# A change to a kernel

A Trainium2 kernel in raw Bass. Each change is traced through the code before it is run; then its result is given, and at the end why.

## The inputs

From the reference program:

~~~python
D_MODEL = 1024
BATCH = 1
SEQ = 256
DEPTH = 2
N_A_LAYERS = DEPTH // 2
N_B_LAYERS = DEPTH - N_A_LAYERS
NSA_HEADS = 16
NSA_KV_HEADS = 4
NSA_GROUP = NSA_HEADS // NSA_KV_HEADS
HEAD_DIM = 64
CMP_BLOCK = 32
CMP_STRIDE = 16
SEL_BLOCK = 64
SEL_TOP_N = 16
WINDOW = 512
PHI_HIDDEN = 256
NSA_Q_W = NSA_HEADS * HEAD_DIM
NSA_KV_W = NSA_KV_HEADS * HEAD_DIM
NSA_IN_W = NSA_Q_W + 6 * NSA_KV_W + 3 * NSA_HEADS
DIFF_HEADS = 8
DIFF_QK_DIM = 64
DIFF_V_DIM = 128
DIFF_Q_W = DIFF_HEADS * 2 * DIFF_QK_DIM
DIFF_V_W = DIFF_HEADS * DIFF_V_DIM
ROT_DIM = HEAD_DIM // 4
ROPE_THETA = 500000.0
FFN_DIM = 2752
CONV_WIDTH = 3
Q_BLOCK = 128
EPS = 1e-6
NEG = -1e30
FORCE = 1e4
kernel_name = "yoco_nsa_diffattn_convglu_trunk"
_drawn_inputs = setup_inputs
def setup_inputs(seed: int = 0) -> dict:
    key = jax.random.key(seed)
    ks = jax.random.split(key, 24)
    f32 = jnp.float32
    def nrm(k, shape, fan):
        return jax.random.normal(k, shape, f32) * (fan ** -0.5)
    def gain(k, shape):
        return 1.0 + 0.02 * jax.random.normal(k, shape, f32)
    NA, NB = N_A_LAYERS, N_B_LAYERS
    return {
        "x": jax.random.normal(ks[0], (BATCH, SEQ, D_MODEL), f32),
        "attn_norm_g": gain(ks[1], (DEPTH, D_MODEL)),
        "ffn_norm_g": gain(ks[2], (DEPTH, D_MODEL)),
        "nsa_w_in": nrm(ks[3], (NA, D_MODEL, NSA_IN_W), D_MODEL),
        "nsa_w_out": nrm(ks[4], (NA, NSA_Q_W, D_MODEL), NSA_Q_W),
        "nsa_phi_pe": 0.1 * jax.random.normal(ks[5], (NA, 2, CMP_BLOCK, HEAD_DIM), f32),
        "nsa_phi_w1": nrm(ks[6], (NA, 2, CMP_BLOCK * HEAD_DIM, PHI_HIDDEN), CMP_BLOCK * HEAD_DIM),
        "nsa_phi_b1": 0.02 * jax.random.normal(ks[7], (NA, 2, PHI_HIDDEN), f32),
        "nsa_phi_w2": nrm(ks[8], (NA, 2, PHI_HIDDEN, HEAD_DIM), PHI_HIDDEN),
        "kv_norm_g": gain(ks[9], (D_MODEL,)),
        "kv_w": nrm(ks[10], (D_MODEL, DIFF_Q_W + DIFF_V_W), D_MODEL),
        "diff_w_q": nrm(ks[11], (NB, D_MODEL, DIFF_Q_W), D_MODEL),
        "diff_lambda": 0.1 * jax.random.normal(ks[12], (NB, 4, DIFF_QK_DIM), f32),
        "diff_subln_g": gain(ks[13], (NB, DIFF_V_DIM)),
        "diff_w_out": nrm(ks[14], (NB, DIFF_V_W, D_MODEL), DIFF_V_W),
        "ffn_w_in": nrm(ks[15], (DEPTH, D_MODEL, 2 * FFN_DIM), D_MODEL),
        "ffn_conv_w": nrm(ks[16], (DEPTH, CONV_WIDTH, 2 * FFN_DIM), CONV_WIDTH),
        "ffn_conv_b": 0.02 * jax.random.normal(ks[17], (DEPTH, 2 * FFN_DIM), f32),
        "ffn_w_out": nrm(ks[18], (DEPTH, FFN_DIM, D_MODEL), FFN_DIM),
        "final_norm_g": gain(ks[19], (D_MODEL,)),
    }
def setup_inputs(seed=0):
    import zlib
    import numpy as np
    out = dict(_drawn_inputs(seed))
    spreads = {}
    factors = {'attn_norm_g': 3.997,
     'nsa_phi_b1': 5.357,
     'kv_norm_g': 4.29,
     'diff_subln_g': 22.225,
     'final_norm_g': 8.031,
     'ffn_norm_g': 2.855,
     'ffn_conv_b': 3.061}
    for name, (base, spread) in spreads.items():
        noise = np.random.default_rng([zlib.crc32(name.encode()), seed]).standard_normal(out[name].shape)
        drawn = base * np.exp(spread * noise) if base else spread * noise
        out[name] = jnp.asarray(drawn.astype(out[name].dtype))
    for name, factor in factors.items():
        out[name] = (out[name] * factor).astype(out[name].dtype)
    return out
~~~

## The kernel

This version passes the check below. Parts that the changes do not touch are left out, as marked.

~~~python
import math
from contextlib import ExitStack
import numpy as np
import concourse.bass as bass
from concourse import mybir
F32 = mybir.dt.float32
F32R = mybir.dt.float32r
BF16 = mybir.dt.bfloat16
I32 = mybir.dt.int32
ALU = mybir.AluOpType
ACT = mybir.ActivationFunctionType
AX = mybir.AxisListType
P = 128
D, S = 1024, 256
TT = S // P
# ... lines 16 to 23 left out
FFN = 2752
NJ = -(-FFN // P)
LAM_INIT = 0.8 - 0.6 * math.exp(-0.3)
LAM_OUT = 1 - LAM_INIT
EPS = 1e-6
# ... lines 29 to 31 left out
GROUPS = [("cmp", 2 * KV_W), ("q", 6 * HD), ("q", 5 * HD), ("q", 5 * HD + 3 * HEADS), ("k", 2 * KV_W), ("v", 2 * KV_W)]
Q_HEAD0 = [0, 0, 6, 11]
Q_HEADS = [0, 6, 5, 5]
NG = len(GROUPS)
# ... lines 36 to 41 left out
C_KV, N_KV = C_F0 + NJ, 8
# ... lines 43 to 45 left out
C_END = C_F1 + NJ
# ... lines 47 to 57 left out
NCOL = O_B1 + 2 * PHI
def width_of(s):
    return 4 * GROUPS[s // 2][1] if s < N_A else W
def stage_of(s):
    return s if s < C_WO else s + N_PHI
def is_ffn(s):
# ... lines 64 to 72 stand in the diff
hid_pre hid_z hid_z2 hid_w hid_y hid_t hid_ready hidT_bank hidT_ready kcmp_bank kcmp_ready vcmp_bank vcmp_ready
cmp_scores cmp_masked cmp_max cmp_shift cmp_exp cmp_sum cmp_recip cmp_gate cmp_valid cmp_p cmpT_bank cmpT_ready
scores smax negmax probs recip factor scaled_p pT_bank pT_act pT_dve oT_bank oT_act oT_hi oT_lo
x_new u_bank conv0 gate1 val1 gate2 val2 silu prod a_hi a_lo
dk_bank dk_act dk_dve dq_bank dq_done dv_done
# ... lines 78 to 85 stand in the diff
        sem = {n: ctx.enter_context(nc.semaphore(n)) for n in SEMS}
        stage_full = [sem["stage0_full"], sem["stage1_full"]]
        stage_out_full = [sem["stage_out0_full"], sem["stage_out1_full"]]
        x = sb("x", [P, TT, D])
        cols = sb("cols", [P, NCOL])
        ident = sb("ident", [P, P])
        identb = sb("identb", [P, P], BF16)
# ... lines 93 to 97 left out
        wout_hi = sb("wout_hi", [P, 2, D], F32R)
        wout_lo = sb("wout_lo", [P, 2, D], F32R)
# ... lines 100 to 113 left out
        stat = sb("stat", [P, 660])
# ... lines 115 to 142 left out
        vcmp = tokB_flat.rearrange("p (h d) -> p h d", h=HEADS)
        xs = tokB_flat.rearrange("p (t c) -> p t c", t=TT)
        o_tok = tokB_flat.rearrange("p (t h d) -> p t h d", t=TT, h=DH)
        final_g = tokA_flat[:, 0:D]
        vals_nsa = vals[:, :, :].rearrange("p t (y g u d) -> p t y g u d", y=2, g=KVH, u=2)
# ... lines 148 to 153 stand in the diff
        den = stat[:, 136:200].rearrange("p (u c) -> p u c", c=4)
        rec = stat[:, 200:264].rearrange("p (u c) -> p u c", c=4)
        fac = stat[:, 264:328].rearrange("p (u c) -> p u c", c=4)
        cmx = stat[:, 328:360].rearrange("p (t h) -> p t h", t=TT)
        csum = stat[:, 360:392].rearrange("p (t h) -> p t h", t=TT)
        crec = stat[:, 392:424].rearrange("p (t h) -> p t h", t=TT)
        cfac = stat[:, 424:456].rearrange("p (t h) -> p t h", t=TT)
        gz = stat[:, 456:552].rearrange("p (t c) -> p t c", t=TT)
        lam2 = stat[:, 552:554]
        lame = stat[:, 554:556]
        neg_lam = stat[:, 556:557]
        sq_sub = stat[:, 560:576]
        ms_sub = stat[:, 576:592]
        rstd_sub = stat[:, 592:608]
        newton_sub = stat[:, 628:644]
# ... lines 169 to 178 left out
        def _(sp):
            for t in range(TT):
                sp.dma_start(x[:, t, :], a_x[t]).then_inc(sem["x_in"], 16)
            sp.dma_start(ident[:, :], a_ident).then_inc(sem["ident_in"], 16)
            sp.dma_start(cols[:, 0:O_PE], a_cols[:, 0:O_PE]).then_inc(sem["gains_in"], 16)
            def load(n, dst, src, prev_s, prev_phi):
                if prev_s is not None:
                    sp.wait_ge(sem["in_lo"], prev_s + 1)
                if prev_phi is not None:
                    sp.wait_ge(sem["phi_used"], prev_phi + 1)
                sp.dma_start(dst, src).then_inc(stage_full[n % 2], 16)
            def load_main(s, src, width):
                n = stage_of(s)
                prev_phi = n - 2 - N_A if C_WO <= s < C_WO + 2 else None
                prev_s = s - 2 if s >= 2 and prev_phi is None else None
                load(n, stage[:, n % 2, 0:width], src, prev_s, prev_phi)
            for s in range(N_A):
                w4 = width_of(s)
# ... lines 197 to 203 stand in the diff
            for i in range(N_WO):
                load_main(C_WO + i, a_wo[i], W)
            ffn_in = a_ffn_in.rearrange("l j p c -> (l j) p c")
            ffn_out = a_ffn_out.rearrange("l j p c -> (l j) p c")
            def load_ffn(layer, first):
                f0 = layer * NJ
                for j in range(2):
                    load_main(first + j, a_ffn_in[layer, j], W)
                    if layer:
                        sp.wait_ge(sem["conv_params"], f0 + j - 1)
                    sp.dma_start(stage_out[:, j, :], a_ffn_out[layer, j]).then_inc(stage_out_full[j], 16)
                with sp.Fori(f0, f0 + NJ - 3, 2) as n:
                    for b in range(2):
                        sp.wait_ge(sem["in_lo"], n + (first - f0 + b + 1))
                        sp.dma_start(stage[:, b, :], ffn_in[2 + b:][n]).then_inc(stage_full[b], 16)
                        sp.wait_ge(sem["conv_params"], n + (b + 1))
                        sp.dma_start(stage_out[:, b, :], ffn_out[2 + b:][n]).then_inc(stage_out_full[b], 16)
            load_ffn(0, C_F0)
            for i in range(N_KV):
                load_main(C_KV + i, a_kv[i], W)
            for i in range(N_DQ):
                load_main(C_DQ + i, a_dq[i], W)
            for i in range(N_DO):
                load_main(C_DO + i, a_do[i], W)
            sp.wait_ge(sem["dk_bank"], 4)
# ... lines 229 to 235 stand in the diff
        def _(pe_):
            mm = pe_.matmul
            cmask2 = cmask[:, :].unsqueeze(1).to_broadcast([P, 2, P])
            def three(out, xh, xl, wh, wl, start, stop):
                mm(out, xh, wh, start=start, stop=False)
# ... lines 241 to 245 left out
            def xT(inst, src, waits):
                for b in range(4):
                    waits(b)
                    for kk in range(2):
                        for t in range(TT):
                            k = 2 * b + kk
                            last = pe_.transpose(free_banks[b][:, (kk * TT + t) * P:(kk * TT + t + 1) * P],
                                                 src[:, t, k * P:(k + 1) * P], ident[:, :])
                    last.then_inc(sem["xT_bank"], 1)
            def project(s0, h_hi, h_lo, out, width, k_tiles, h_waits=None, between=None):
                for half in range(2):
# ... lines 257 to 260 left out
                    for k in range(k_tiles):
                        kk = half * k_tiles + k
                        if h_waits is not None:
                            pe_.wait_ge(sem["xT_hi"], h_waits + kk + 1)
                            pe_.wait_ge(sem["xT_lo"], h_waits + kk + 1)
# ... lines 266 to 268 left out
                    last.then_inc(sem["in_used"], 1)
                    if half == 0 and between is not None:
                        between()
            def out_project(s0, h_hi, h_lo, h_waits, per_chunk, between=None):
                for c in range(4):
# ... lines 274 to 277 left out
                    for t in range(TT):
# ... lines 279 to 284 left out
                        if c == 3 and t == 0:
                            last.then_inc(sem["y0_ready"], 1)
                    last.then_inc(sem["in_used"], 1)
                    if between is not None:
                        between(c)
            def ffn(layer, first):
                f0 = layer * NJ
                def up(j, b, h_waits=None):
# ... lines 293 to 295 left out
                    for g in range(2):
                        for k in range(KT):
                            if h_waits is not None and g == 0:
                                pe_.wait_ge(sem["xT_hi"], h_waits + max(k + 1, 2))
                                pe_.wait_ge(sem["xT_lo"], h_waits + max(k + 1, 2))
# ... lines 301 to 307 left out
                    last.then_inc(sem["in_used"], 1)
                def down(j, b, start, stop):
                    pe_.wait_ge(sem["a_lo"], j + (f0 + 1))
                    pe_.wait_ge(sem["out_lo"], j + (f0 + 1))
                    for t in range(TT):
# ... lines 313 to 315 left out
                        if stop and t == 0:
                            last.then_inc(sem["y0_ready"], 1)
                    last.then_inc(sem["out_used"], 1)
# ... lines 319 to 328 left out
            pe_.wait_ge(sem["ident_in"], 16)
# ... lines 330 to 344 left out
            def wait_x(b):
                if b == 0:
                    pe_.wait_ge(sem["x_in"], 16 * TT)
            xT(0, x, wait_x)
            for g, (kind, width) in enumerate(GROUPS):
# ... lines 350 to 354 left out
                if g == 1:
                    pe_.wait_ge(sem["proj_act"], 1)
                    perm = ident[:, :].rearrange("p (u r) -> p r u", r=2)
# ... lines 358 to 368 left out
            for pr in range(2):
                pe_.wait_ge(sem["qT_act"], 4)
                pe_.wait_ge(sem["qT_dve"], 4)
                for y in range(2):
                    for t in range(TT):
                        last = pe_.transpose(psT[:, pr, (y * TT + t) * P:(y * TT + t + 1) * P],
                                             k_tok[:, t, 4 * y + 2 * pr:4 * y + 2 * pr + 2, :].rearrange("p h d -> p (h d)"), ident[:, :])
# ... lines 376 to 382 stand in the diff
                g, t, m2 = UNITS[u]
                m, nk = 2 * g + m2, (t + 1) * P
                if u < 2:
                    pe_.wait_ge(sem["proj_act"], NG - 1 + u)
                    pe_.wait_ge(sem["proj_dve"], NG - 1 + u)
# ... lines 388 to 390 left out
                for e in range(2):
# ... lines 392 to 394 left out
                    last = mm(bank[:, :, t * P:nk], identb[:, :], cmask2, start=False, stop=True)
# ... lines 396 to 433 left out
            for v in range(2):
                for half in range(2):
# ... lines 436 to 441 left out
                    last.then_inc(sem["phi_used"], 1)
# ... lines 443 to 487 left out
            def wait_scaled(n):
                def f(b):
                    pe_.wait_ge(sem["scaled_dve" if b < 2 else "scaled_act"], TT * n)
                return f
            xT(1, xs, wait_scaled(1))
            ffn(0, C_F0)
            def wait_x1(b):
                if b == 0:
                    pe_.wait_ge(sem["x_new"], 2 * TT)
# ... lines 497 to 507 left out
            for g in range(6):
                if g >= 2:
                    pe_.wait_ge(sem["proj_act"], NG + g - 1)
                    pe_.wait_ge(sem["proj_dve"], NG + g - 1)
# ... lines 512 to 514 left out
                if g == 3:
                    pe_.wait_ge(sem["rope_done"], 4 + 2)
                    pe_.wait_ge(sem["xT_hi"], 4 * KT)
                    pe_.wait_ge(sem["xT_lo"], 4 * KT)
# ... lines 519 to 526 left out
            pe_.wait_ge(sem["proj_act"], NG + 6)
            pe_.wait_ge(sem["proj_dve"], NG + 6)
# ... lines 529 to 582 left out
            xT(3, xs, wait_scaled(2))
            ffn(1, C_F1)
        @block.gpsimd
        def _(pool):
            for s in (C_WO, C_WO + 1):
                n = stage_of(s)
                pool.wait_ge(stage_full[n % 2], 16 * (n // 2 + 1))
                pool.wait_ge(sem["in_used"], s - 1)
# ... lines 591 to 599 left out
        def _(act):
            def split(s, halves=(0, 1)):
                n, w = stage_of(s), width_of(s)
                act.wait_ge(stage_full[n % 2], 16 * (n // 2 + 1))
                if s >= 2:
                    act.wait_ge(sem["in_used"], s - 1)
                for h in halves:
                    cs = slice(h * w // 2, (h + 1) * w // 2)
                    act.activation(win_hi[:, s % 2, cs], stage[:, n % 2, cs], ACT.Copy).then_inc(sem["in_hi"], 1)
            def h_hi(dst, off, inst, lo_done=0, ks=range(KT)):
                for k in ks:
                    if k % 2 == 0:
                        act.wait_ge(sem["xT_bank"], 4 * inst + k // 2 + 1)
                        if lo_done:
# ... lines 614 to 625 stand in the diff
            def x_in(t):
                act.wait_ge(sem["x_in"], 16 * TT)
            def x_new(n):
                def f(t):
                    act.wait_ge(sem["x_new"], TT * n + t + 1)
                return f
            def ffn(layer, first, normalise):
                f0 = layer * NJ
                def split_in(j, b, h):
                    slot = (first + b) % 2
                    if h == 0:
                        act.wait_ge(stage_full[slot], 8 * j + (16 * (stage_of(first + b) // 2 + 1) - 8 * b))
                        act.wait_ge(sem["in_used"], j + (first - 1))
                    act.activation(win_hi[:, slot, h * W // 2:(h + 1) * W // 2], stage[:, slot, h * W // 2:(h + 1) * W // 2],
                                   ACT.Copy).then_inc(sem["in_hi"], 1)
                def split_out(j, b, wait=True):
                    act.wait_ge(stage_out_full[b], 8 * j + (8 * f0 + 16 - 8 * b))
                    if wait:
                        act.wait_ge(sem["out_used"], j + (f0 - 1))
                    act.activation(wout_hi[:, b, :], stage_out[:, b, 0:D], ACT.Copy).then_inc(sem["out_hi"], 1)
                def step(j, b, split_next=True, split_wout=True, late=False):
# ... lines 647 to 649 left out
                    for g in range(2):
                        if g == 1:
                            act.wait_ge(sem["in_used"], j + (first + 1))
                        act.activation(conv[:, b, g, :], (psT, psO)[g][:, b, 0:S], ACT.Identity,
                                       bias=prm[:, b, 4 * g + 3:4 * g + 4], scale=prm[:, b, 4 * g + 2:4 * g + 3]).then_inc(sem["conv0"], 1)
# ... lines 655 to 661 left out
                    if not (isinstance(j, int) and j + f0 < 2):
                        act.wait_ge(sem["out_used"], j + (f0 - 1))
                    act.activation(act_hi[:, b, :], prod[:, b, :], ACT.Copy).then_inc(sem["a_hi"], 1)
# ... lines 665 to 675 left out
                split_in(1, 1, 1)
                step(0, 0)
                step(1, 1)
                with act.Fori(0, NJ // 2 - 2) as i:
                    for b in range(2):
# ... lines 681 to 686 stand in the diff
            h_hi(hA_hi, O_AG, 0, ks=range(4, KT))
            split(1)
            norm(0, x_in)
            for c in range(N_A):
                if c % 2 and c < N_A - 1:
                    g = c // 2
                    kind, width = GROUPS[g]
                    if g == 0:
                        act.wait_ge(sem["rstd"], 1)
                    act.wait_ge(sem["in_used"], c + 1)
                    for t in range(TT):
                        bank = psA[:, 2 * (g % 2) + t, :]
                        r = rstd[:, t:t + 1]
                        if kind == "cmp":
                            last = act.activation(kvc[:, t, :], bank, ACT.Copy, scale=r)
                        if kind == "q":
                            nh, h0 = Q_HEADS[g], Q_HEAD0[g]
                            if g == 3:
                                act.activation(gz[:, t, :], bank[:, nh * HD:width], ACT.Copy, scale=r).then_inc(sem["gate_z"], 1)
                            last = act.activation(tokA[:, t, h0:h0 + nh, :], bank[:, 0:nh * HD].rearrange("p (h d) -> p h d", d=HD),
                                                  ACT.Copy, scale=r)
                        if kind == "k":
                            last = act.activation(k_tok[:, t, :, :], bank.rearrange("p (h d) -> p h d", d=HD), ACT.Copy, scale=r)
                    last.then_inc(sem["proj_act"], 1)
                    if g == 3:
                        act.wait_ge(sem["gate_z"], 2)
                        act.activation(gz, gz, ACT.Exp, scale=-1.0).then_inc(sem["gate_e"], 1)
                if c + 2 < N_A:
                    split(c + 2)
                if c == 3:
                    for v in range(2):
                        act.wait_ge(sem["pair_T"], v + 1)
                        for r in range(2):
                            act.activation(pairs[r * 64:r * 64 + 64, v, 0:KVH:2, :].rearrange("p h (t u) -> p h t u", t=TT),
                                           psT[0:64, v, :].rearrange("p (h t r u) -> p r h t u", h=2, t=TT, r=2)[:, r],
                                           ACT.Copy).then_inc(sem["pair_act"], 1)
                if c in (9, 10):
                    for i in range(4 * (c - 9), 4 * (c - 9) + 4, 2):
                        act.wait_ge(sem["qT_bank"], i + 1)
                        act.activation(qT[:, i:i + 2, :].rearrange("p m q -> p (m q)"), free_banks[i % 4], ACT.Copy).then_inc(sem["qT_act"], 1)
            act.wait_ge(sem["zero"], 3)
            for pr in range(2):
                act.wait_ge(sem["kT_bank"], pr + 1)
                for e in range(2):
                    act.activation(keysT[e * 64:e * 64 + 64, e, 2 * pr * 512:(2 * pr + 1) * 512], psT[0:64, pr, :],
                                   ACT.Copy).then_inc(sem["kT_act"], 1)
            act.wait_ge(sem["in_used"], N_A)
            act.activation(vals_nsa[:, 1, :, :, :, :].rearrange("p y g u d -> p (y g) u d"),
                           psA[:, 3, :].rearrange("p (h d) -> p h d", d=HD).unsqueeze(2).to_broadcast([P, 8, 2, HD]),
                           ACT.Copy, scale=rstd[:, 1:2]).then_inc(sem["proj_act"], 1)
# ... lines 737 to 749 left out
            def nsa_rest(u):
# ... lines 751 to 755 left out
                act.activation(pT[:, (u // 2) % 2, 0:2 * nb, 2 * m2, :], psT[:, 0, 0:2 * nb * P].rearrange("p (i q) -> p i q", q=P),
                               ACT.Copy).then_inc(sem["pT_act"], 1)
            def oT_hi(w):
                g, t = w // TT, w % TT
                act.wait_ge(sem["oT_bank"], w + 1)
                for e in range(2):
                    act.activation(hB_hi[e * 64:e * 64 + 64, 2 * g:2 * g + 2, t * P:(t + 1) * P],
                                   psO[e * 64:e * 64 + 64, w % 2, :].rearrange("p (m e q) -> p e m q", m=2, e=2)[:, e],
                                   ACT.Copy).then_inc(sem["oT_hi"], 1)
# ... lines 765 to 768 left out
            act.activation(hid_b, hid_a, ACT.Tanh, scale=math.sqrt(2 / math.pi)).then_inc(sem["hid_t"], 1)
# ... lines 770 to 772 left out
            act.activation(hidT.rearrange("p t c -> p (t c)"), psO[:, 1, 0:128], ACT.Copy, scale=0.5).then_inc(sem["hidT_ready"], 1)
            act.activation(hidTv.rearrange("p t g r c -> p (t g) r c"),
                           psO[:, 1, 128:256].rearrange("p (x c) -> p x c", c=CP).unsqueeze(2).to_broadcast([P, 2 * KVH, 8, CP]),
                           ACT.Copy, scale=0.5).then_inc(sem["hidT_ready"], 1)
            act.wait_ge(sem["kcmp_bank"], 1)
            for e in range(2):
                act.activation(kcT[e * 64:e * 64 + 64, e, :, :].rearrange("p g c -> p (g c)"), psO[e * 64:e * 64 + 64, 0, 0:64],
                               ACT.Copy).then_inc(sem["kcmp_ready"], 1)
            exps(3, 1, "", free_nsa)
            act.wait_ge(sem["cmp_shift"], 1)
            act.activation(cmp_p, cmp_s, ACT.Exp, scale=SCALE).then_inc(sem["cmp_exp"], 1)
            for u in range(2, NU):
                nsa_rest(u)
                if u == 3:
                    act.wait_ge(sem["cmpT_bank"], 1)
                    act.activation(cmp_pT.rearrange("p t b q -> p (t b q)"), psO[:, 1, :], ACT.Copy).then_inc(sem["cmpT_ready"], 1)
# ... lines 789 to 800 left out
            act.wait_ge(sem["rstd"], 3)
            for c in range(12):
                g = c // 2
                if c % 2:
                    act.wait_ge(sem["in_used"], C_KV + c + 1)
# ... lines 806 to 815 left out
                if c == 7:
                    for i in range(4):
                        act.wait_ge(sem["dk_bank"], i + 1)
                        act.activation(keysT[0:64, 0, i * 512:(i + 1) * 512], free_banks[i][0:64, :], ACT.Copy).then_inc(sem["dk_act"], 1)
# ... lines 820 to 822 left out
            for i in range(0, 4):
                act.wait_ge(sem["dq_bank"], i + 1)
                act.activation(qrT[:, 2 * i:2 * i + 2, :].rearrange("p m q -> p (m q)"), free_banks[i], ACT.Copy).then_inc(sem["dq_done"], 1)
# ... lines 826 to 844 left out
            head_squares(ND - 1)
            for b in range(4):
                if b == 3:
                    split(C_DO + 2)
                act.wait_ge(sem["oT2_bank"], b + 1)
                act.activation(hB_hi[:, 2 * b:2 * b + 2, :].rearrange("p m q -> p (m q)"), free_banks[b], ACT.Copy,
# ... lines 851 to 857 stand in the diff
            def split(s, halves=(0, 1)):
                n, w = stage_of(s), width_of(s)
                for h in halves:
                    cs = slice(h * w // 2, (h + 1) * w // 2)
                    dve.wait_ge(sem["in_hi"], 2 * s + h + 1)
                    last = dve.tensor_tensor(win_lo[:, s % 2, cs], stage[:, n % 2, cs], win_hi[:, s % 2, cs].bitcast(F32), sub)
                if 1 in halves:
                    last.then_inc(sem["in_lo"], 1)
            n_hi = [0]
            n_newton = [0]
            n_y = [0]
            def h_lo(dst, src_hi, off, inst, ks=range(KT)):
                for k in ks:
                    n_hi[0] += 1
# ... lines 872 to 881 stand in the diff
                    dve.scalar_tensor_tensor(t, out, -0.5, out, ALU.mult, ALU.mult).then_inc(sem["newton"], 1)
                    newton_done()
                    dve.tensor_tensor(t, t, m, ALU.mult).then_inc(sem["newton"], 1)
                    newton_done()
                    dve.scalar_tensor_tensor(out, t, 1.5, out, ALU.add, ALU.mult).then_inc(sem["newton" if it < 2 else out_sem], 1)
# ... lines 887 to 893 stand in the diff
            def rope(src, dst, nh):
                n_rope[0] += 1
                half = ROT // 2
                t1, t2 = rope_t[:, 0, :, 0:nh, :], rope_t[:, 1, :, 0:nh, :]
                c = cosv.unsqueeze(2).to_broadcast([P, TT, nh, ROT])
                dve.tensor_tensor(t1, src[:, :, :, 0:ROT], c, ALU.mult).then_inc(sem["rope_t1"], 1)
                for a in range(2):
                    sn = sinv[:, :, a * half:(a + 1) * half].unsqueeze(2).to_broadcast([P, TT, nh, half])
                    dve.tensor_tensor(t2[:, :, :, a * half:(a + 1) * half], src[:, :, :, (1 - a) * half:(2 - a) * half], sn,
                                      ALU.mult).then_inc(sem["rope_t2"], 1)
                dve.wait_ge(sem["rope_t1"], n_rope[0])
# ... lines 905 to 911 stand in the diff
                        dve.wait_ge(sem["y0_ready"], n_y[0])
# ... lines 913 to 921 stand in the diff
                f0 = layer * NJ
                def split_in(j, b, h):
                    slot = (first + b) % 2
                    dve.wait_ge(sem["in_hi"], 2 * j + (2 * first + h + 1))
                    cs = slice(h * W // 2, (h + 1) * W // 2)
# ... lines 927 to 929 left out
                def split_out(j, b):
                    dve.wait_ge(sem["out_hi"], j + (f0 + 1))
                    dve.tensor_tensor(wout_lo[:, b, :], stage_out[:, b, 0:D], wout_hi[:, b, :].bitcast(F32), sub).then_inc(sem["out_lo"], 1)
                    dve.tensor_copy(prm[:, b, :], stage_out[:, b, D:OW]).then_inc(sem["conv_params"], 1)
                def tap(j, b, g, k, wait, done):
                    wait()
                    dve.scalar_tensor_tensor(conv[:, b, g, k:S], (psT, psO)[g][:, b, 0:S - k], prm[:, b, 4 * g + 2 - k:4 * g + 3 - k],
                                             conv[:, b, g, k:S], ALU.mult, ALU.add).then_inc(sem[done], 1)
                def step(j, b, split_next=True, split_wout=True):
# ... lines 939 to 946 left out
                    dve.tensor_tensor(prod[:, b, :], silu[:, b, :], conv[:, b, 1, :], ALU.mult).then_inc(sem["prod"], 1)
# ... lines 948 to 960 left out
                with dve.Fori(0, NJ // 2 - 1) as i:
                    for b in range(2):
                        step(2 * i + b, b)
                step(NJ - 2, 0, layer == 0)
                step(NJ - 1, 1, False, False)
            dve.memset(keysT[64:128, 0, :], 0.0).then_inc(sem["zero"], 1)
            dve.memset(keysT[0:64, 1, :], 0.0).then_inc(sem["zero"], 1)
            dve.wait_ge(sem["gains_in"], 16)
# ... lines 969 to 978 stand in the diff
                if c % 2 and kind != "v":
                    dve.wait_ge(sem["in_used"], c + 1)
                    if kind == "q":
                        nh, h0 = Q_HEADS[g], Q_HEAD0[g]
                        dve.wait_ge(sem["proj_act"], g + 1)
# ... lines 984 to 993 left out
                if c + 2 < N_A:
                    split(c + 2)
# ... lines 996 to 1010 left out
                if c == 7:
                    dve.wait_ge(sem["gate_e"], 1)
                    dve.tensor_scalar(gz, gz, 1.0, None, ALU.add).then_inc(sem["gate_e1"], 1)
                    dve.wait_ge(sem["gate_e1"], 1)
                    dve.reciprocal(gates[:, :, :, :].rearrange("p t h c -> p t (h c)"), gz).then_inc(sem["gates_ready"], 1)
# ... lines 1016 to 1024 left out
            dve.wait_ge(sem["in_used"], N_A)
            dve.tensor_scalar(vals_nsa[:, 0, :, :, :, :].rearrange("p y g u d -> p (y g) u d"),
                              psA[:, 2, :].rearrange("p (h d) -> p h d", d=HD).unsqueeze(2).to_broadcast([P, 8, 2, HD]),
                              rstd[:, 0:1], None, ALU.mult).then_inc(sem["proj_dve"], 1)
            lam_in = cols[:, O_LAM:O_COS].rearrange("p (a b d) -> p a b d", a=2, b=2)
            dve.tensor_tensor(rope_t[:, 0, :, 0:4, :].rearrange("p a h r -> p a (h r)"), lam_in[:, :, 0, :], lam_in[:, :, 1, :], ALU.mult).then_inc(sem["lam_prod"], 1)
            dve.wait_ge(sem["lam_prod"], 1)
            dve.tensor_reduce(lam2, rope_t[:, 0, :, 0:4, :].rearrange("p a h r -> p a (h r)"), AX.X, ALU.add).then_inc(sem["lam_sum"], 2)
            def maxima(u, t, pre):
# ... lines 1034 to 1038 left out
                dve.tensor_scalar(nmx[:, u, :], mx[:, u, :], -SCALE, None, ALU.mult).then_inc(sem[pre + "negmax"], 1)
            def reciprocals(u, pre):
                dve.wait_ge(sem[pre + "probs"], 4 * (u + 1))
                dve.reciprocal(rec[:, u, :], den[:, u, :]).then_inc(sem[pre + "recip"], 1)
# ... lines 1043 to 1053 left out
            def scale_probs(u):
# ... lines 1055 to 1057 left out
                dve.tensor_tensor(fac[:, u, :].rearrange("p (e y) -> p e y", e=2), rec[:, u, :].rearrange("p (e y) -> p e y", e=2),
                                  gates[:, t, h0:h0 + 2, 1:3], ALU.mult).then_inc(sem["factor"], 1)
                dve.wait_ge(sem["factor"], u + 1)
                for e in range(2):
                    for y in range(2):
                        pr_ = probs[:, u % 2, e, y, 0:(t + 1) * P]
                        dve.tensor_scalar(pr_, pr_, fac[:, u, 2 * e + y:2 * e + y + 1], None, ALU.mult).then_inc(sem["scaled_p"], 1)
# ... lines 1065 to 1074 left out
            dve.wait_ge(sem["phi_used"], N_PHI)
            dve.tensor_tensor(hid, psO[0:64, 0, :].rearrange("p (v f) -> p v f", v=2), b1, ALU.add).then_inc(sem["hid_z"], 1)
            copy_pT(0)
            dve.wait_ge(sem["hid_z"], 1)
            dve.tensor_tensor(hid_a, hid, hid, ALU.mult).then_inc(sem["hid_z2"], 1)
            dve.wait_ge(sem["hid_z2"], 1)
            dve.tensor_scalar(hid_b, hid_a, 0.044715, 1.0, ALU.mult, ALU.add).then_inc(sem["hid_w"], 1)
            dve.wait_ge(sem["hid_w"], 1)
            dve.tensor_tensor(hid_a, hid_b, hid, ALU.mult).then_inc(sem["hid_y"], 1)
            maxima(2, 1, "")
            dve.wait_ge(sem["hid_t"], 1)
            dve.scalar_tensor_tensor(hid, hid_b, 1.0, hid, ALU.add, ALU.mult).then_inc(sem["hid_ready"], 1)
            copy_pT(1)
            maxima(3, 1, "")
            for t in range(TT):
                dve.wait_ge(sem["cmp_scores"], t + 1)
                mk = cols[:, O_CM + t * CP:O_CM + (t + 1) * CP].unsqueeze(1).unsqueeze(1).to_broadcast([P, 2, 2, CP])
                for mq in range(2):
                    for a in range(2):
# ... lines 1094 to 1096 left out
                        dve.tensor_tensor(dst, src, mk, ALU.add).then_inc(sem["cmp_masked"], 1)
# ... lines 1098 to 1103 left out
            for b in range(2):
                dve.tensor_tensor(vcmp[:, 8 * b:8 * b + 8, :].rearrange("p (g j) d -> p g j d", g=2),
                                  psO[:, 1, 2 * b * P:(2 * b + 2) * P].rearrange("p (g d) -> p g d", g=2).unsqueeze(2).to_broadcast([P, 2, 4, P]),
                                  rowmask.rearrange("p (g j) -> p g j", g=2).unsqueeze(3).to_broadcast([P, 2, 4, P]),
                                  ALU.mult).then_inc(sem["vcmp_ready"], 1)
            scale_probs(2)
            def compressed_probs():
                dve.wait_ge(sem["cmp_exp"], 1)
                dve.tensor_reduce(csum, cmp_p, AX.X, ALU.add).then_inc(sem["cmp_sum"], 1)
                dve.wait_ge(sem["cmp_sum"], 1)
                dve.reciprocal(crec, csum).then_inc(sem["cmp_recip"], 1)
                dve.wait_ge(sem["cmp_recip"], 1)
                dve.tensor_tensor(cfac, crec, gates[:, :, :, 0], ALU.mult).then_inc(sem["cmp_gate"], 1)
                dve.wait_ge(sem["cmp_gate"], 1)
                dve.tensor_tensor(cfac, cfac, cols[:, O_CV:O_CV + TT].unsqueeze(2).to_broadcast([P, TT, HEADS]), ALU.mult).then_inc(sem["cmp_valid"], 1)
                dve.wait_ge(sem["cmp_valid"], 1)
                dve.tensor_tensor(cmp_p, cmp_p, cfac.unsqueeze(3).to_broadcast(bc), ALU.mult).then_inc(sem["cmp_p"], 1)
# ... lines 1121 to 1144 left out
            for c in range(12):
                g = c // 2
                if c % 2:
                    dve.wait_ge(sem["in_used"], C_KV + c + 1)
                    if g in (0, 1, 4, 5):
                        dst = tokA if g < 2 else tokB
                        dve.wait_ge(sem["proj_act"], NG + g + 1)
# ... lines 1152 to 1154 left out
                    else:
                        dve.tensor_scalar(vals[:, 0, (g - 2) * 512:(g - 1) * 512], psA[:, 2 * (g % 2), :], rstd[:, 0:1], None, ALU.mult).then_inc(sem["proj_dve"], 1)
# ... lines 1157 to 1164 left out
            dve.tensor_scalar(neg_lam, neg_lam, -LAM_INIT, None, ALU.add).then_inc(sem["lam_ready"], 1)
            dve.wait_ge(sem["lam_ready"], 1)
            ND = DH // 2 * TT
            def mix_probs(u):
# ... lines 1169 to 1172 left out
                dve.scalar_tensor_tensor(fac[:, u, 0:2], d2[:, :, 0], neg_lam, r2[:, :, 1], ALU.mult, ALU.mult).then_inc(sem["dfactor"], 1)
                dve.wait_ge(sem["dfactor"], u + 1)
                for e in range(2):
                    p0 = probs[:, u % 2, e, 0, 0:nk]
                    dve.scalar_tensor_tensor(p0, probs[:, u % 2, e, 1, 0:nk], fac[:, u, e:e + 1], p0, ALU.mult, ALU.add).then_inc(sem["dmixed"], 1)
            def out_heads(u):
                hp, t = u // TT, u % TT
                dve.wait_ge(sem["do_bank"], u + 1)
                for e in range(2):
                    dve.tensor_scalar(o_tok[:, t, 2 * hp + e, :], psO[:, u % 2, e * DV:(e + 1) * DV], rec[:, u, 2 * e:2 * e + 1],
                                      None, ALU.mult).then_inc(sem["do_ready"], 1)
            r_sub = rstd_sub.rearrange("p (t h) -> p t h", t=TT)
            def heads_rstd(half):
# ... lines 1186 to 1188 left out
                dve.tensor_scalar(part(ms_sub), part(sq_sub), 1.0 / (DV * LAM_OUT ** 2), EPS / LAM_OUT ** 2, ALU.mult, ALU.add).then_inc(sem["sub_ms"], 1)
# ... lines 1190 to 1192 left out
            def scale_heads(b):
                hs = slice(2 * b, 2 * b + 2)
                dve.tensor_tensor(o_tok[:, :, hs, :], o_tok[:, :, hs, :], r_sub[:, :, hs].unsqueeze(3).to_broadcast([P, TT, 2, DV]),
                                  ALU.mult).then_inc(sem["sub_scaled"], 1)
            def heads_lo(b):
                dve.wait_ge(sem["oT_hi"], 2 * KVH * TT + b + 1)
                dve.scalar_tensor_tensor(hB_lo[:, 2 * b:2 * b + 2, :].rearrange("p m q -> p (m q)"), free_banks[b], gain(O_SG, 0),
                                         hB_hi[:, 2 * b:2 * b + 2, :].rearrange("p m q -> p (m q)").bitcast(F32), ALU.mult, sub).then_inc(sem["oT_lo"], 1)
# ... lines 1201 to 1220 left out
            heads_lo(1)
            heads_rstd(1)
            scale_heads(2)
            scale_heads(3)
            heads_lo(2)
            split(C_DO + 2)
# ... lines 1227 to 1237 stand in the diff
        k, n = w.shape
        return np.ascontiguousarray(w.reshape(k // P // per, per, P, n).transpose(0, 2, 1, 3).reshape(-1, P, per * n))
    def col(v):
        return v.reshape(-1, P).T
    win = i["nsa_w_in"][0]
    q, kv, gt = win[:, :HEADS * HD], win[:, HEADS * HD:HEADS * HD + 6 * KV_W], win[:, HEADS * HD + 6 * KV_W:]
    kc, vc, ks, vs, kw, vw = (kv[:, n * KV_W:(n + 1) * KV_W] for n in range(6))
    groups = [np.concatenate([kc, vc], 1), q[:, :6 * HD], q[:, 6 * HD:11 * HD], np.concatenate([q[:, 11 * HD:], gt], 1),
              np.concatenate([ks, kw], 1), np.concatenate([vs, vw], 1)]
    arrays = {f"w_group{n}": ktiles(g, 4) for n, g in enumerate(groups)}
    arrays["x_tiles"] = i["x"].reshape(TT, P, D)
    arrays["w_phi"] = ktiles(i["nsa_phi_w1"][0].reshape(2 * CMP_BLOCK * HD, PHI), 8)
    arrays["w_nsa_out"] = ktiles(i["nsa_w_out"][0], 2)
    def column_groups(w):
        return np.concatenate([ktiles(w[:, n:n + 512], 4) for n in range(0, w.shape[1], 512)], 0)
    arrays["w_kv"] = column_groups(i["kv_w"])
    arrays["w_dq"] = column_groups(i["diff_w_q"][0])
    arrays["w_dout"] = ktiles(i["diff_w_out"][0], 2)
    pad = NJ * P - FFN
    fin = np.pad(i["ffn_w_in"].reshape(2, D, 2, FFN), ((0, 0), (0, 0), (0, 0), (0, pad)))
    fin = fin.reshape(2, KT, P, 2, NJ, P).transpose(0, 4, 2, 1, 3, 5).reshape(2, NJ, P, W)
    fout = np.pad(i["ffn_w_out"], ((0, 0), (0, pad), (0, 0))).reshape(2, NJ, P, D)
# ... lines 1260 to 1267 left out
    rowmask = ((rows[:, None] // CP == np.arange(8)[None, :]) & (rows[:, None] % CP < NCMP)).astype(f)
    lam = np.broadcast_to(i["diff_lambda"][0].reshape(1, -1), (P, 4 * HD))
    inv = np.float32(500000.0) ** (-np.arange(ROT // 2, dtype=f) / f(ROT // 2))
    ang = np.arange(S, dtype=f)[:, None] * inv[None, :]
    cos, sin = np.cos(ang).astype(f), np.sin(ang).astype(f)
    def tok(v):
        return v.reshape(TT, P, -1).transpose(1, 0, 2).reshape(P, -1)
    pos = np.arange(S)
    visible = (np.arange(CP)[None, :] * CMP_STRIDE + CMP_BLOCK - 1 <= pos[:, None]) & (np.arange(CP)[None, :] < NCMP)
    cmp_mask = np.where(visible, 0.0, NEG).astype(f)
    cmp_any = visible.any(1, keepdims=True).astype(f)
    b1 = np.broadcast_to(i["nsa_phi_b1"][0].reshape(1, -1), (P, 2 * PHI))
    table = [col(i["attn_norm_g"][0]), col(i["attn_norm_g"][1]), col(i["ffn_norm_g"][0]), col(i["ffn_norm_g"][1]), col(i["kv_norm_g"]),
             i["diff_subln_g"][0][:, None], pe, w2, rowmask, lam, tok(np.concatenate([cos, cos], 1)), tok(np.concatenate([-sin, sin], 1)),
             tok(cmp_mask), tok(cmp_any), b1]
    arrays["param_cols"] = np.ascontiguousarray(np.concatenate(table, 1).astype(f))
    assert arrays["param_cols"].shape == (P, NCOL)
    arrays["ident"] = np.eye(P, dtype=f)
    arrays["final_g"] = np.ascontiguousarray(np.broadcast_to(i["final_norm_g"][None, :], (P, D)))
    return arrays
def kernel(**inputs):
    import ml_dtypes
# ... lines 1290 to 1302 stand in the diff
~~~

## The check

Each version is built for the chip and then run in the instruction-level simulator with its race detector on. The run must end, and the outputs must be finite and agree with the reference within bounds. A version can fail by a data race, a semaphore race, a deadlock, NaN or inf, wrong values, a read of memory that it has not written, or a refusal by the build. The simulator fills memory that was never written with NaN and refuses most reads of bytes that still belong to an earlier tile. The race detector takes semaphore waits and drains, with what follows from them, as order. Queue order serves between TensorE's matmuls and transposes, except in the row-tile case below; on another engine it does not order a compute instruction's write after an earlier compute instruction's read, whatever the distance. It also counts as data races, when nothing orders them, two engines on one PSUM bank and 32-partition quadrant, reads included; two matmuls from different row tiles of one tiling mode into one bank and quadrant; and two Pool instructions in which different Q7 cores both read or both write the same 16 partitions, the cores being counted from each operand's start partition. A wait on an engine's compute instruction covers its earlier compute instructions. Most reads of SBUF or PSUM bytes last written under another tensor's name are refused, padding included.

## Change 1, to the kernel above

~~~diff
--- before.py
+++ after.py
@@ -64,9 +64,9 @@
     return C_F0 <= s < C_KV or C_F1 <= s < C_END
 def ffn_before(s):
     return max(0, min(s - C_F0, NJ)) + max(0, min(s - C_F1, NJ))
-SEMS = """x_in gains_in params_in ident_in mask_in identb_in final_in stage0_full stage1_full stage_out0_full stage_out1_full phi_used
+SEMS = """x_in gains_in params_in ident_in mask_in identb_ready final_in stage0_full stage1_full stage_out0_full stage_out1_full phi_used
 in_hi in_lo in_used out_hi out_lo out_used conv_params
-newton xT_bank xT_hi xT_lo square mean_sq root rstd scaled_dve scaled_act y0_ready
+newton xT_bank xT_hi xT_lo square mean_sq mean_sq_t root rstd scaled_dve scaled_act y0_ready
 proj proj_act proj_dve rope_ready rope_t1 rope_t2 rope_done gate_z gate_e gate_e1 gates_ready
 pair_T pair_act pair_dve blocks_ready zero
 qT_bank qT_act qT_dve kT_bank kT_act kT_dve
@@ -78,8 +78,8 @@
 lam_prod lam_sum lam_exp lam_diff lam_ready
 dscores dsmax dnegmax dprobs drecip dfactor dscaled dmixed dT_bank dT_ready do_bank do_sq do_ready
 sub_ms sub_root sub_rstd sub_scaled oT2_bank
-out_scaled out_ready stored""".split()
-def build(nc, a_x, a_cols, a_ident, a_identb, a_mask, a_groups, a_phi, a_wo, a_ffn_in, a_ffn_out, a_kv, a_dq, a_do, a_final, a_out):
+x_gain out0_ready out1_ready stored""".split()
+def build(nc, a_x, a_cols, a_ident, a_mask, a_groups, a_phi, a_wo, a_ffn_in, a_ffn_out, a_kv, a_dq, a_do, a_final, a_out):
     with ExitStack() as ctx:
         def sb(name, shape, dt=F32):
             return ctx.enter_context(nc.sbuf_tensor(name, shape, dt))
@@ -148,6 +148,7 @@
         ssq = stat[:, 0:TT]
         ms = stat[:, 2:2 + TT]
         rstd = stat[:, 4:4 + TT]
+        root = stat[:, 6:6 + TT]
         newton = stat[:, 610:610 + TT]
         mx = stat[:, 8:72].rearrange("p (u c) -> p u c", c=4)
         nmx = stat[:, 72:136].rearrange("p (u c) -> p u c", c=4)
@@ -197,7 +198,6 @@
                 load_main(s, a_groups[s // 2][s % 2], w4)
                 if s == 1:
                     sp.dma_start(cols[:, O_PE:NCOL], a_cols[:, O_PE:NCOL]).then_inc(sem["params_in"], 16)
-                    sp.dma_start(identb[:, :], a_identb).then_inc(sem["identb_in"], 16)
                     sp.dma_start(cmask[:, :], a_mask).then_inc(sem["mask_in"], 16)
             for i in range(N_PHI):
                 load(N_A + i, stage[:, i % 2, 0:W], a_phi[i], N_A - 2 + i if i < 2 else None, i - 2 if i >= 2 else None)
@@ -229,7 +229,7 @@
             sp.dma_start(final_g, a_final).then_inc(sem["final_in"], 16)
             load_ffn(1, C_F1)
             for t in range(TT):
-                sp.wait_ge(sem["out_ready"], t + 1)
+                sp.wait_ge(sem[("out0_ready", "out1_ready")[t]], 1)
                 sp.dma_start(a_out[t], x[:, t, :]).then_inc(sem["stored"], 16)
             sp.wait_ge(sem["stored"], 16 * TT)
         @block.tensor
@@ -376,7 +376,7 @@
                 last.then_inc(sem["kT_bank"], 1)
             pe_.wait_ge(sem["kT_act"], 4)
             pe_.wait_ge(sem["kT_dve"], 4)
-            pe_.wait_ge(sem["identb_in"], 16)
+            pe_.wait_ge(sem["identb_ready"], 1)
             pe_.wait_ge(sem["mask_in"], 16)
             UNITS = [(g, t, m2) for g in range(KVH) for t in range(TT) for m2 in range(2)]
             def nsa_scores(u):
@@ -614,12 +614,15 @@
                             act.wait_ge(sem["xT_lo"], lo_done + k + 2)
                     act.activation(dst[:, k, :], free_banks[k // 2][:, (k % 2) * S:(k % 2 + 1) * S], ACT.Copy,
                                    scale=gain(off, k)).then_inc(sem["xT_hi"], 1)
-            def norm(n, wait_x):
+            def norm(n, wait_x, roots=None):
                 for t in range(TT):
                     wait_x(t)
                     act.activation(squares[:, t, :], x[:, t, :], ACT.Square, accum_out=ssq[:, t:t + 1]).then_inc(sem["square"], 1)
+                    if roots is not None:
+                        act.wait_ge(sem["mean_sq_t"], TT * roots + t + 1)
+                        act.activation(root[:, t:t + 1], ms[:, t:t + 1], ACT.Sqrt).then_inc(sem["root"], 1)
             def normalise(n, wait_x):
-                norm(n, wait_x)
+                norm(n, wait_x, n // 2)
                 act.wait_ge(sem["rstd"], n + 1)
                 for t in range(TT):
                     act.activation(xs[:, t, D // 2:D], x[:, t, D // 2:D], ACT.Copy, scale=rstd[:, t:t + 1]).then_inc(sem["scaled_act"], 1)
@@ -681,6 +684,8 @@
                         step(2 * i + (2 + b), b)
                 step(NJ - 2, 0, layer == 0)
                 step(NJ - 1, 1, layer == 0, False, layer == 0)
+            act.wait_ge(sem["ident_in"], 16)
+            act.activation(identb[:, :], ident[:, :], ACT.Copy).then_inc(sem["identb_ready"], 1)
             act.wait_ge(sem["gains_in"], 16)
             h_hi(hA_hi, O_AG, 0, ks=range(4))
             split(0)
@@ -851,7 +856,10 @@
                                scale=gain(O_SG, 0)).then_inc(sem["oT_hi"], 1)
             split(C_DO + 3)
             ffn(1, C_F1, lambda: normalise(3, x_new(2)))
-            norm(4, x_new(3))
+            norm(4, x_new(3), 2)
+            act.wait_ge(sem["x_gain"], 1)
+            act.wait_ge(sem["rstd"], 5)
+            act.activation(x[:, 0, :], xs[:, 0, :], ACT.Copy, scale=rstd[:, 0:1]).then_inc(sem["out0_ready"], 1)
         @block.vector
         def _(dve):
             sub = ALU.subtract
@@ -872,10 +880,10 @@
                     dve.wait_ge(sem["xT_hi"], n_hi[0] + n_hi[0] % 2)
                     dve.scalar_tensor_tensor(dst[:, k, :], free_banks[k // 2][:, (k % 2) * S:(k % 2 + 1) * S], gain(off, k),
                                              src_hi[:, k, :].bitcast(F32), ALU.mult, sub).then_inc(sem["xT_lo"], 1)
+            def newton_done():
+                n_newton[0] += 1
+                dve.wait_ge(sem["newton"], n_newton[0])
             def rsqrt(m, t, out, out_sem):
-                def newton_done():
-                    n_newton[0] += 1
-                    dve.wait_ge(sem["newton"], n_newton[0])
                 dve.tensor_scalar(out.bitcast(I32), m.bitcast(I32), -0.5, float(0x5F3759DF), ALU.mult, ALU.add).then_inc(sem["newton"], 1)
                 for it in range(3):
                     newton_done()
@@ -887,7 +895,7 @@
             def norm(n):
                 dve.wait_ge(sem["square"], TT * (n + 1))
                 dve.tensor_scalar(ms, ssq, 1.0 / D, EPS, ALU.mult, ALU.add).then_inc(sem["mean_sq"], 1)
-                dve.wait_ge(sem["mean_sq"], n + 1)
+                dve.wait_ge(sem["mean_sq"], n // 2 + 1)
                 rsqrt(ms, newton, rstd, "rstd")
                 dve.wait_ge(sem["rstd"], n + 1)
             n_rope = [0]
@@ -905,7 +913,7 @@
                 dve.wait_ge(sem["rope_t2"], 2 * n_rope[0])
                 dve.tensor_tensor(dst[:, :, :, 0:ROT], t1, t2, ALU.add).then_inc(sem["rope_done"], 1)
                 dve.wait_ge(sem["rope_done"], n_rope[0])
-            def add_y(done, count):
+            def add_y(done, count, after=None):
                 n_y[0] += 1
                 for t in range(TT):
                     if t == 0:
@@ -913,9 +921,26 @@
                     else:
                         dve.wait_ge(sem[done], count)
                     dve.tensor_tensor(x[:, t, :], psA[:, 2 * t:2 * t + 2, :].rearrange("p n c -> p (n c)"), x[:, t, :], ALU.add).then_inc(sem["x_new"], 1)
+                    if after is not None:
+                        after(t)
+            def mean_square(n, roots):
+                def f(t):
+                    dve.wait_ge(sem["square"], TT * n + t + 1)
+                    dve.tensor_scalar(ms[:, t:t + 1], ssq[:, t:t + 1], 1.0 / D, EPS, ALU.mult, ALU.add).then_inc(sem["mean_sq_t"], 1)
+                return f
+            def rstd_of_root(n, roots):
+                dve.wait_ge(sem["root"], TT * (roots + 1))
+                dve.reciprocal(rstd, root).then_inc(sem["newton"], 1)
+                newton_done()
+                dve.scalar_tensor_tensor(newton, rstd, -0.5, rstd, ALU.mult, ALU.mult).then_inc(sem["newton"], 1)
+                newton_done()
+                dve.tensor_tensor(newton, newton, ms, ALU.mult).then_inc(sem["newton"], 1)
+                newton_done()
+                dve.scalar_tensor_tensor(rstd, newton, 1.5, rstd, ALU.add, ALU.mult).then_inc(sem["rstd"], 1)
+                dve.wait_ge(sem["rstd"], n + 1)
             def normalise(n, chunks):
-                add_y("in_used", chunks)
-                norm(n)
+                add_y("in_used", chunks, mean_square(n, n // 2))
+                rstd_of_root(n, n // 2)
                 for t in range(TT):
                     dve.tensor_scalar(xs[:, t, 0:D // 2], x[:, t, 0:D // 2], rstd[:, t:t + 1], None, ALU.mult).then_inc(sem["scaled_dve"], 1)
             def ffn(layer, first, normalise):
@@ -969,10 +994,10 @@
             h_lo(hA_lo, hA_hi, O_AG, 0, range(4))
             split(0)
             h_lo(hA_lo, hA_hi, O_AG, 0, range(4, KT))
+            split(1)
             norm(0)
             dve.memset(kcT, 0.0).then_inc(sem["zero"], 1)
             dve.memset(blocks[:, :, :, :, NCMP:CP], 0.0).then_inc(sem["zero"], 1)
-            split(1)
             for c in range(N_A):
                 g = c // 2
                 kind, width = GROUPS[g]
@@ -1227,11 +1252,18 @@
             heads_lo(3)
             split(C_DO + 3)
             ffn(1, C_F1, lambda: normalise(3, C_DO + N_DO))
-            add_y("out_used", 2 * NJ)
-            norm(4)
             dve.wait_ge(sem["final_in"], 16)
-            for t in range(TT):
-                dve.scalar_tensor_tensor(x[:, t, :], x[:, t, :], rstd[:, t:t + 1], final_g, ALU.mult, ALU.mult).then_inc(sem["out_ready"], 1)
+            final_mean = mean_square(4, 2)
+            def times_gain(t):
+                if t == 0:
+                    final_mean(t)
+                dve.tensor_tensor(xs[:, t, :], x[:, t, :], final_g, ALU.mult).then_inc(sem["x_gain"], 1)
+                if t == 1:
+                    final_mean(t)
+            add_y("out_used", 2 * NJ, times_gain)
+            rstd_of_root(4, 2)
+            dve.wait_ge(sem["x_gain"], 2)
+            dve.tensor_scalar(x[:, 1, :], xs[:, 1, :], rstd[:, 1:2], None, ALU.mult).then_inc(sem["out1_ready"], 1)
 def _layout(i):
     f = np.float32
     def ktiles(w, per):
@@ -1290,13 +1322,12 @@
     import concourse.bacc as bacc
     from concourse.bass_utils import run_bass_kernel_spmd
     arrays = _layout({k: np.asarray(v) for k, v in inputs.items()})
-    arrays["identb"] = np.eye(P).astype(ml_dtypes.bfloat16)
     arrays["causal"] = np.where(np.arange(P)[None, :] <= np.arange(P)[:, None], 0.0, NEG).astype(ml_dtypes.bfloat16)
     nc = bacc.Bacc("TRN2", target_bir_lowering=False, num_devices=1)
     arrays = {f"in_{n}": a for n, a in arrays.items()}
     ap = {n[3:]: nc.dram_tensor(n, a.shape, mybir.dt.from_np(a.dtype), kind="ExternalInput").ap() for n, a in arrays.items()}
     out = nc.dram_tensor("out", (TT, P, D), F32, kind="ExternalOutput").ap()
-    build(nc, ap["x_tiles"], ap["param_cols"], ap["ident"], ap["identb"], ap["causal"], [ap[f"w_group{g}"] for g in range(NG)],
+    build(nc, ap["x_tiles"], ap["param_cols"], ap["ident"], ap["causal"], [ap[f"w_group{g}"] for g in range(NG)],
           ap["w_phi"], ap["w_nsa_out"], ap["w_ffn_in"], ap["w_ffn_out"], ap["w_kv"], ap["w_dq"], ap["w_dout"], ap["final_g"], out)
     r = run_bass_kernel_spmd(nc, [arrays], core_ids=[0])
     return r.results[0]["out"].reshape(1, S, D)
~~~

### Trace

1. The diff, hunk by hunk.
- `SEMS`: `identb_in` becomes `identb_ready`, `mean_sq_t` is added, and `out_scaled out_ready` become `x_gain out0_ready out1_ready`. `build` loses `a_identb`.
- `root = stat[:, 6:8]` is new.
- SP: the `identb` DMA goes, and the stores wait on one semaphore per half.
- PE: waits `identb_ready` ≥ 1.
- ACT: `norm` gains a per-token-tile Sqrt, `identb` is made by a Copy, and the last scaling of `x[:, 0]` moves here.
- DVE: `newton_done` is hoisted, the `mean_sq` wait becomes `n // 2 + 1`, and `add_y` gets `after`. `mean_square` and `rstd_of_root` are new, `split(1)` moves before `norm(0)`, and the tail is rewritten through `xs`.
- Host: the `identb` array and argument go.

2. Names and space. The argument lists match: `a_x, a_cols, a_ident, a_mask, a_groups` against `x_tiles, param_cols, ident, causal, [groups]`. `root` takes stat columns 6 and 7, between `rstd` (4:6) and `mx` (from 8), so it is free among the printed views. The semaphore list comes to about 134 names, below the 256 on the core, of which some are reserved.

3. `identb`. Who writes it before PE reads it? `act.wait_ge(sem["ident_in"], 16)` and then the Copy with `identb_ready` +1. SP issues the ident DMA second, without a wait. PE waits for 1 before `nsa_scores`. The Copy turns 0 and 1 into bf16 exactly. No later write to `identb` is printed.

4. `split(1)` before `norm(0)` on DVE. It needs `in_hi` 3 and 4. ACT's `split(1)` comes after its `h_hi(... range(4, KT))` and before its own `norm(0)`, and for s=1 it has no `in_used` wait. ACT's squares do not wait for DVE's norm. Then `norm(0)` on DVE waits `square` ≥ 2. The `zero` increments keep their order, so 3 still means `kcT`. No cycle.

5. Which norms use which counter? n=0 and n=2 keep the whole-tile `norm` with `mean_sq`: waits 0//2+1 = 1 and 2//2+1 = 2, one increment each. n=1, 3, 4 use roots 0, 1, 2 with `mean_sq_t`: ACT waits 1,2 / 3,4 / 5,6, against two DVE increments each. `root` is awaited at 2, 4, 6. The norm(2) call sites are not printed; `rstd` ≥ 3 and `xT_hi` at `4 * KT` fit an unscaled third norm.

6. Can the interleaving hang? For n=1, DVE adds t=0 (`x_new` 1) and waits `square` ≥ 3. ACT needs only `x_new` ≥ 0+0+1, then squares (`square` 3) and waits `mean_sq_t` ≥ 1. DVE gives the mean, then waits `in_used` for t=1, which depends on PE matmuls already under way. ACT does root 0 and waits `x_new` 2. DVE adds, and then needs `square` 4. ACT never needs add 1 before square 0. For n=3 the numbers are `square` 7 and 8, and `x_new` 5 and 6 by `x_new(2)`. For n=4 they are `square` 9 and 10, and `x_new` 7 and 8. No cycle.

7. Newton counts. `rsqrt` makes 1+3+3+2 = 9 `newton` increments and calls `newton_done` 9 times. `rstd_of_root` makes 3 and calls it 3 times; its last operation goes to `rstd`, awaited at n+1. Values: y = 1/root, t = -0.5·y², t·m, (t+1.5)·y, which is a Newton step for m^-1/2. The Trainium skill's ScalarE page gives Sqrt a loose budget but measures at most 58 ULP on [1,2); the Newton step squares the relative error away.

8. Could `ssq`, `ms`, `root`, `rstd` or `newton` be overwritten under a reader?
- ACT rewrites `ssq` only after an `x_new` wait on a DVE add that is later than the old read.
- `ms` is read by ACT's Sqrt. The next write of `ms` follows `wait_ge(sem["root"], ...)`. DVE's own read in t·m carries `newton`, which is awaited.
- `root` is rewritten after `mean_sq_t`, a DVE increment behind the old reciprocal.
- `rstd`: older ACT reads lie before the awaited root. Older DVE reads lie before the mean that ACT awaited, so the wait on `root` covers them also.
- `newton` as temporary: its last reader increments `rstd`, which is awaited.
The Trainium skill's VectorE page warns that a back-to-back dependent pair is stale without a wait. Every pair here has one.

9. Final tail, by hand. DVE awaits `final_in`; SP issued that load before `load_ffn(1, C_F1)`, so it can arrive. At t=0: add, `square` ≥ 9, mean, then `xs[:,0] = x[:,0]·final_g` (`x_gain` 1). At t=1: add after `out_used` 2·NJ, gain (`x_gain` 2), `square` ≥ 10, mean. The gain reads `x[:, t]` right after the add wrote it. At t=0 the add is ordered through `x_new`→ACT→`square` 9. At t=1, is anything between? The add increments `x_new` and the next DVE instruction is `tensor_tensor(xs[:, 1, :], x[:, 1, :], final_g)`; no wait stands between them, because `final_mean(1)` comes only afterwards.

10. Does that matter? `add_y` for t=1 writes `x[:, 1, :]`, 1024 fp32 per partition, and the gain reads the same bytes on the same engine. Its only increment is `x_new` 8, awaited by ACT alone at that moment. The check takes waits and drains as order, and between compute instructions of one engine queue order serves only for TensorE's matmuls and transposes, the row-tile case apart; for another engine the text denies order explicitly for a write after a read. The VectorE page measured a `tensor_copy` seeing the writer's last columns stale with no semaphore and no intervening operation. The instruction before the gain is exactly the add. The passing code puts waits on its printed same-engine dependent pairs: `newton_done`, `hid_z`, `gate_e1`, `rope_t1`, `cmp_sum`.

11. Is there an indirect order? `final_in` was awaited earlier, and `out_used` was awaited before the add. `square` 10, which would carry the order through ACT, is awaited after the gain. Nothing in the printed path orders add 1 before gain 1. In the older code the multiply came after `norm(4)`, behind `square` ≥ 10.

12. Rest of the tail. ACT writes `x[:, 0]` after `x_gain` ≥ 1 and `rstd` ≥ 5; its square of tile 0 is behind the awaited root. DVE writes `x[:, 1]` after `x_gain` ≥ 2 and root 6. `xs` was last read by PE in `xT(3, ...)`, well before `y0_ready`. SP waits for each half. Where `squares` lives is left out, so nothing is concluded on overlap with `xs[:, 1]`.

13. Weighing. Counts, values and progress hold. One access stands unordered on every schedule: the DVE read of `x[:, 1, :]` by the gain directly behind the DVE add that writes it. The forecast is a data race reported there, in the last stage of the run.

Verdict before the run: it fails with a data race (chance of passing: 10 in 100).

### Result

The version failed with a data race.

~~~text
RaceCondition: Single-core race (core 0)
READ(x) without proper synchronization with prior op WRITE(x) which is DVE instruction #955, but this READ is only synchronized with DVE instructions through #952.
Prior Instruction I-4562 : DVE TensorTensor wait:S[out_used]>=44 out=[dt.float32@x_set+1024:[[2048, 128], [1, 1024]]] in=[dt.float32@psA_set+1024:[[2048, 128], [1, 1024]], dt.float32@x_set+1024:[[2048, 128], [1, 1024]]] op=AluOpType.add  update:S[x_new]++1
[cut]
~~~

## Trying a fix

Steps 9 to 11 found it: prior DVE #955, the add with `out_used` ≥ 44, writes `x` at +1024; the gain reads it synchronized only through #952. The gain needs a wait on `x_new`: 7 or 8. Waiting there, rather than moving `final_mean(1)` forward, keeps the intended order.

~~~diff
--- before.py
+++ after.py
@@ -1258,4 +1258,5 @@
                 if t == 0:
                     final_mean(t)
+                dve.wait_ge(sem["x_new"], 3 * TT + t + 1)
                 dve.tensor_tensor(xs[:, t, :], x[:, t, :], final_g, ALU.mult).then_inc(sem["x_gain"], 1)
                 if t == 1:
~~~

Four printed residual adds give two `x_new` increments each, so the last pair gives 7 and 8, the counts ACT awaits through `x_new(3)`. Each increment belongs to an add issued before the wait, so it cannot hang. The remaining risk is the left-out placement of `squares`: if it shares bytes with `xs`, the gain of tile 1 would race with the ACT square. The other printed accesses of the tail have waits, so a pass is likely. Chance of passing: 83 in 100.

The patched version passed the check.

The run confirms the added order and, under this check, closes the doubt about `squares`; the patched version was not run on a chip. The wait cures the fault and gives up nothing of the change; at t=0 `square` ≥ 9 already orders it. `final_mean(t)` before both gains would mend it too, waiting for ACT. "Four printed residual adds" is wrong: the printed call sites are two, in `normalise` and the tail; the total of four rested on left-out lines.

## Why change 1 failed

The rule comes from the statement of the check: waits and drains give order, and between compute instructions of one engine queue order serves only for TensorE's matmuls and transposes, the row-tile case apart. Before the change the multiply stood behind `norm(4)`, whose wait for `square` ≥ 10 carried the order through ACT.

The Trainium skill's VectorE page also says that the DRAIN after an operation does not make a same-engine read-after-write safe. Its stale cases read a small operand or the writer's tail; the full 1024-column read of this change was not run on a chip.

The trace in hindsight. The forecast was right. Step 9 decided it, with "no wait stands between them"; step 11 ruled out an indirect order.

Recounted: `out_used` 44, `x_new` 7 and 8, `square` 9 and 10, and nine `newton` increments against nine waits all hold. Step 2's "about 134 names" is 136, still below the 256 on the core, of which some are reserved. Step 3 calls the `ident` DMA the second; in the printed code it is the third that SP issues, behind two for `x`, and it still has no wait, so nothing rests on this.

Steps 5 and 6 leaned on call sites that are left out (norm 2, and `x_new(0)` for n=1). Step 12 left open where `squares` lives. The patched version keeps all of that code and adds only the wait, so under this check those doubts close, as does progress in step 6. No second fault was named.

To carry over. When a new instruction on an engine other than TensorE reads what an earlier instruction of the same engine wrote, look for a wait or a drain, or an order that follows from them, between the two on each trip of the loop separately: a wait that precedes the read at t=0 may follow it at t=1.
